# A change to a kernel

A Trainium2 kernel in Tile. Each change is traced through the code before it is run; then its result is given, and at the end why.

## The inputs

From the reference program:

~~~python
D_MODEL = 1024
BATCH = 1
SEQ = 1024
DEPTH = 2
MEM_LEN = 256
Q_BLOCK = 128
MAX_GROUPS = 8
N_BRANCHES = 4
BRANCH_WIDTH = 256
MLA_HEADS = 4
MLA_NOPE = 64
MLA_ROPE = 32
MLA_V = 64
MLA_Q_RANK = 384
MLA_KV_RANK = 256
ROPE_THETA = 10000.0
SB_HEADS = 4
SB_HEAD_DIM = 64
FOX_HEADS = 4
FOX_HEAD_DIM = 64
MEM_HEADS = 4
MEM_HEAD_DIM = 64
MERGE_RANK = 128
RMS_EPS = 1e-6
LN_EPS = 1e-5
DEEPNORM_ALPHA = (2 * DEPTH) ** 0.25
DEEPNORM_BETA = (8 * DEPTH) ** -0.25
IN_SPLITS = (
    MLA_Q_RANK,
    MLA_KV_RANK,
    MLA_ROPE,
    3 * SB_HEADS * SB_HEAD_DIM,
    3 * FOX_HEADS * FOX_HEAD_DIM,
    FOX_HEADS,
    MEM_HEADS * MEM_HEAD_DIM,
    N_BRANCHES * BRANCH_WIDTH,
    MERGE_RANK,
)
IN_WIDTH = sum(IN_SPLITS)
kernel_name = "hybrid_mla_stickbreak_fox_memory_deepnorm"
_drawn_inputs = setup_inputs
def setup_inputs(seed: int = 0) -> dict:
    key = jax.random.key(seed)
    ks = jax.random.split(key, 16)
    f32 = jnp.float32
    def nrm(k, shape, scale):
        return jax.random.normal(k, shape, f32) * scale
    x = nrm(ks[0], (BATCH, SEQ, D_MODEL), 1.0)
    mem = nrm(ks[1], (BATCH, MEM_LEN, D_MODEL), 1.0)
    offsets = jax.random.randint(ks[2], (BATCH, 1), 0, 4096, dtype=jnp.int32)
    positions = (jnp.arange(SEQ, dtype=jnp.int32)[None, :] + offsets).astype(jnp.int32)
    w_in = nrm(ks[3], (DEPTH, D_MODEL, IN_WIDTH), D_MODEL ** -0.5)
    mla_q_norm = 1.0 + nrm(ks[4], (DEPTH, MLA_Q_RANK), 0.02)
    mla_w_qb = nrm(ks[5], (DEPTH, MLA_Q_RANK, MLA_HEADS * (MLA_NOPE + MLA_ROPE)), MLA_Q_RANK ** -0.5)
    mla_kv_norm = 1.0 + nrm(ks[6], (DEPTH, MLA_KV_RANK), 0.02)
    mla_w_kvb = nrm(ks[7], (DEPTH, MLA_KV_RANK, MLA_HEADS * (MLA_NOPE + MLA_V)), MLA_KV_RANK ** -0.5)
    fox_forget_bias = jax.random.uniform(ks[8], (DEPTH, FOX_HEADS), f32, 1.0, 4.0)
    w_mem_kv = nrm(ks[9], (DEPTH, D_MODEL, 2 * MEM_HEADS * MEM_HEAD_DIM), D_MODEL ** -0.5)
    w_merge_up = nrm(ks[10], (DEPTH, MERGE_RANK, N_BRANCHES * D_MODEL), MERGE_RANK ** -0.5)
    w_branch = nrm(ks[11], (DEPTH, N_BRANCHES, BRANCH_WIDTH, D_MODEL), BRANCH_WIDTH ** -0.5 * DEEPNORM_BETA)
    w_out = nrm(ks[12], (DEPTH, D_MODEL, D_MODEL), D_MODEL ** -0.5 * DEEPNORM_BETA)
    ln_gain = 1.0 + nrm(ks[13], (DEPTH, D_MODEL), 0.02)
    ln_bias = nrm(ks[14], (DEPTH, D_MODEL), 0.02)
    return {"x": x, "mem": mem, "positions": positions, "w_in": w_in,
            "mla_q_norm": mla_q_norm, "mla_w_qb": mla_w_qb,
            "mla_kv_norm": mla_kv_norm, "mla_w_kvb": mla_w_kvb,
            "fox_forget_bias": fox_forget_bias, "w_mem_kv": w_mem_kv,
            "w_merge_up": w_merge_up, "w_branch": w_branch, "w_out": w_out,
            "ln_gain": ln_gain, "ln_bias": ln_bias}
def setup_inputs(seed=0):
    import zlib
    import numpy as np
    out = dict(_drawn_inputs(seed))
    spreads = {}
    factors = {'mem': 7.113,
     'mla_q_norm': 8.0,
     'mla_w_qb': 6.643,
     'mla_kv_norm': 8.0,
     'mla_w_kvb': 5.13,
     'fox_forget_bias': 4.014,
     'w_mem_kv': 6.679}
    for name, (base, spread) in spreads.items():
        noise = np.random.default_rng([zlib.crc32(name.encode()), seed]).standard_normal(out[name].shape)
        drawn = base * np.exp(spread * noise) if base else spread * noise
        out[name] = __import__('jax').numpy.asarray(drawn.astype(out[name].dtype))
    for name, factor in factors.items():
        out[name] = (out[name] * factor).astype(out[name].dtype)
    return out
~~~

## The kernel

This version passes the check below.

~~~python
from contextlib import ExitStack
import numpy as np
import concourse.bass as bass
import concourse.tile as tile
from concourse import mybir
from concourse._compat import with_exitstack
from concourse.masks import make_identity
F32 = mybir.dt.float32
F32R = mybir.dt.float32r
I32 = mybir.dt.int32
AF = mybir.ActivationFunctionType
ALU = mybir.AluOpType
AX = mybir.AxisListType
PSUM = bass.MemoryType.PSUM
DRAM = bass.MemoryType.DRAM
P = 128
D = 1024
S = 1024
DEPTH = 2
AHEAD = 2
Q_ORDER = (3, 0, 2, 1)
NB = S // P
KT = D // P
MEM = 256
QR, KVR, ROPE = 384, 256, 32
HALF = 512
BIG = float(2.0**100)
ALPHA = float((2 * DEPTH) ** 0.25)
SB0 = QR + KVR + ROPE
FOX0 = SB0 + 768
FF0 = FOX0 + 768
MQ0 = FF0 + 4
GZ0 = MQ0 + 256
MR0 = GZ0 + 1024
SC64 = 0.125
SC96 = float(np.float32(96.0**-0.5))
TWO_PI = 2.0 * np.pi
ALL = slice(0, P)
def two_pi_parts():
    parts, rest = [], TWO_PI
    for bits in (8, 9, 10):
        e = int(np.floor(np.log2(rest)))
        q = 2.0 ** (e - bits + 1)
        c = np.floor(rest / q) * q
        parts.append(float(c))
        rest -= c
    parts.append(float(np.float32(rest)))
    return parts
@with_exitstack
def decoder_trunk(ctx: ExitStack, tc: tile.TileContext, x, mem, positions, w_in, mla_q_norm, mla_w_qb,
                  mla_kv_norm, mla_w_kvb, fox_forget_bias, w_mem_kv, w_merge_up, w_branch, w_out,
                  ln_gain, ln_bias, out, dump=None):
    nc = tc.nc
    act, dve, pool, pe = nc.scalar, nc.vector, nc.gpsimd, nc.tensor
    cp = ctx.enter_context(tc.tile_pool(name="cp", bufs=1))
    up = ctx.enter_context(tc.tile_pool(name="up", bufs=64))
    wp = ctx.enter_context(tc.tile_pool(name="wp", bufs=7))
    rp = ctx.enter_context(tc.tile_pool(name="rp", bufs=3))
    hp = ctx.enter_context(tc.tile_pool(name="hp", bufs=4))
    tp = ctx.enter_context(tc.tile_pool(name="tp", bufs=2))
    sp = ctx.enter_context(tc.tile_pool(name="sp", bufs=8))
    pst = ctx.enter_context(tc.tile_pool(name="pst", bufs=3, space=PSUM))
    psj = ctx.enter_context(tc.tile_pool(name="psj", bufs=4, space=PSUM))
    psy = ctx.enter_context(tc.tile_pool(name="psy", bufs=1, space=PSUM))
    dp = ctx.enter_context(tc.tile_pool(name="dp", bufs=1, space=DRAM))
    uid = [0]
    def nm(s):
        uid[0] += 1
        return f"{s}_{uid[0]}"
    def U(s, dt=F32R):
        return up.tile([P, HALF], dt, tag="U", name=nm(s))
    def W(s, w=S):
        if w <= HALF:
            return U(s, F32)[:, :w]
        return wp.tile([P, S], F32, tag="W", name=nm(s))[:, :w]
    def TMP(s="tmp"):
        return tp.tile([P, HALF], F32, tag="tmp", name=nm(s))
    def SM(s, n=1):
        return sp.tile([P, 16], F32, tag="sm", name=nm(s))[:, :n]
    def PJ(s="pj"):
        return psj.tile([P, HALF], F32, tag="pj", name=nm(s))
    def PT(s="pt"):
        return pst.tile([P, HALF], F32, tag="pt", name=nm(s))
    def PS(s="sc"):
        return psj.tile([P, HALF], F32, tag="pj", name=nm(s))
    def f(ap):
        return ap.bitcast(F32)
    table_load = [None]
    table_users = []
    def after(later, earlier):
        tc.add_manual_dep(later.ins, earlier.ins.name,
                          mybir.DependencyInfo(mybir.DependencyClass.NoSync, mybir.DependencyReason.DATA), reason="table")
    def tfn(*args, **kw):
        i = act.activation(*args, **kw)
        if table_load[0] is not None:
            after(i, table_load[0])
        table_users.append(i)
    def table(name):
        i = act.preload_act_table_set(name)
        for u in table_users:
            after(i, u)
        table_users.clear()
        table_load[0] = i
    def split_evac(src, h, l, scale=None):
        if scale is None:
            act.copy(h, src)
            dve.tensor_tensor(l, src, f(h), ALU.subtract)
        else:
            act.activation(h, src, AF.Copy, scale=scale)
            dve.scalar_tensor_tensor(l, src, scale, f(h), ALU.mult, ALU.subtract)
    def split_pool(src, h, l):
        pool.tensor_scalar(h, src, 1.0, 1.0, ALU.mult, ALU.mult)
        pool.tensor_tensor(l, src, f(h), ALU.subtract)
    ident = cp.tile([P, P], F32, name="ident")
    make_identity(nc, ident)
    ident_r = cp.tile([P, P], F32R, name="ident_r")
    act.copy(ident_r, ident)
    mask = cp.tile([P, S], F32, name="mask")
    pool.memset(mask, 0.0)
    pool.affine_select(mask[:, S - P:], mask[:, S - P:], [[-1, P]], ALU.is_ge, -BIG, base=0, channel_multiplier=1)
    strict = cp.tile([P, P], F32, name="strict")
    pool.memset(strict, 0.0)
    pool.affine_select(strict, strict, [[-1, P]], ALU.is_gt, -BIG, base=0, channel_multiplier=1)
    strict_r = cp.tile([P, P], F32R, name="strict_r")
    act.copy(strict_r, strict)
    ones = cp.tile([P, P], F32, name="ones")
    pool.memset(ones, 1.0)
    tri = cp.tile([P, P], F32, name="tri")
    pool.affine_select(tri, ones, [[1, P]], ALU.is_ge, 0.0, base=0, channel_multiplier=-1)
    pos_i = cp.tile([P, NB], I32, name="pos_i")
    nc.sync.dma_start(pos_i, positions.rearrange("o (b p) -> p (o b)", p=P), allow_slow_non_contiguous=True)
    pos_f = cp.tile([P, NB], F32, name="pos_f")
    dve.tensor_copy(pos_f, pos_i)
    inv = cp.tile([P, 16], F32, name="inv")
    freqs = (10000.0 ** (-np.arange(0, ROPE, 2, dtype=np.float64) / ROPE)).astype(np.float32)
    for j in range(16):
        pool.memset(inv[:, j:j + 1], float(freqs[j]))
    cosT = cp.tile([P, NB, 16], F32, name="cosT")
    sinT = cp.tile([P, NB, 16], F32, name="sinT")
    ang = wp.tile([P, NB, 16], F32, tag="W", name="ang")
    turns = wp.tile([P, NB, 16], F32, tag="W", name="turns")
    for b in range(NB):
        dve.tensor_scalar(ang[:, b, :], inv, pos_f[:, b:b + 1], 1.0, ALU.mult, ALU.mult)
    parts = two_pi_parts()
    magic = float(1.5 * 2.0**23)
    for dst, shift in ((sinT, 0.0), (cosT, 0.25)):
        dve.tensor_scalar(turns, ang, float(1.0 / TWO_PI), shift, ALU.mult, ALU.add)
        dve.tensor_scalar(turns, turns, magic, 1.0, ALU.add, ALU.mult)
        dve.tensor_scalar(turns, turns, -magic, 1.0, ALU.add, ALU.mult)
        prev = ang
        for c in parts:
            dve.scalar_tensor_tensor(dst, turns, -c, prev, ALU.mult, ALU.add)
            prev = dst
        if shift:
            dve.tensor_scalar(dst, dst, float(TWO_PI * shift), 1.0, ALU.add, ALU.mult)
        dve.tensor_scalar(dst, dst, 3.1415925, -3.1415925, ALU.min, ALU.max)
        tfn(dst, dst, AF.Sin)
    xs = dp.tile([S, D], F32, name="xs")
    ckv_d = dp.tile([S, KVR], F32, name="ckv_d")
    cq_d = dp.tile([QR, S], F32, name="cq_d")
    y_d = dp.tile([2 * KVR, S], F32, name="y_d")
    def rsqrt(dst, m, n):
        t = SM("rs_t", n)
        tfn(t, m, AF.Ln)
        tfn(dst, t, AF.Exp, scale=-0.5)
        dve.tensor_tensor(t, dst, dst, ALU.mult)
        dve.tensor_tensor(t, t, m, ALU.mult)
        dve.tensor_scalar(t, t, -0.5, 1.5, ALU.mult, ALU.add)
        dve.tensor_tensor(dst, dst, t, ALU.mult)
    xT = {}
    def transpose_x(half, tiles):
        for k in range(KT):
            ps = PT("xtp")
            for t in range(4):
                pe.transpose(ps[:, t * P:(t + 1) * P], tiles[t](k), ident)
            h, l = U("xTh"), U("xTl")
            split_evac(ps, h, l)
            xT[(k, half)] = (h, l)
    def wload(src, nk, c0, cols, queue=None):
        v = src.rearrange("(k p) c -> p k c", p=P)
        res = []
        per = HALF // cols
        for k0 in range(0, nk, per):
            n = min(per, nk - k0)
            raw = rp.tile([P, HALF], F32, tag="wr", name=nm("wr"))[:, :n * cols].rearrange("p (k c) -> p k c", c=cols)
            nc.sync.dma_start(raw, v[:, k0:k0 + n, c0:c0 + cols])
            wh = hp.tile([P, HALF], F32R, tag="wh", name=nm("wh"))[:, :n * cols].rearrange("p (k c) -> p k c", c=cols)
            wl = hp.tile([P, HALF], F32R, tag="wl", name=nm("wl"))[:, :n * cols].rearrange("p (k c) -> p k c", c=cols)
            split_pool(raw, wh, wl)
            for k in range(n):
                res.append((wh[:, k, :], wl[:, k, :]))
        return res
    def wload_u(src, nk, c0, cols, tag):
        res = []
        for k in range(nk):
            raw = rp.tile([P, HALF], F32, tag="wr", name=nm("wr"))[:, :cols]
            nc.sync.dma_start(raw, src[k * P:(k + 1) * P, c0:c0 + cols])
            wh, wl = U(tag + "h")[:, :cols], U(tag + "l")[:, :cols]
            split_pool(raw, wh, wl)
            res.append((wh, wl))
        return res
    def passes(ps, stat, mov, nk):
        for k in range(nk):
            (ah, al), (bh, bl) = stat[k], mov[k]
            pe.matmul(ps, ah, bh, start=k == 0, stop=False)
            pe.matmul(ps, ah, bl, start=False, stop=False)
            pe.matmul(ps, al, bh, start=False, stop=k == nk - 1)
            yield
    pending = []
    class Stream:
        def __init__(self):
            self.todo = []
            self.ready = []
            self.pieces = 0
        def add(self, src, nk, c0, cols=P):
            self.todo.append((src, nk, c0, cols))
        def pull(self):
            while self.todo and self.pieces < 2:
                src, nk, c0, cols = self.todo.pop(0)
                n = -(-nk * cols // HALF)
                self.ready.append((n, wload(src, nk, c0, cols)))
                self.pieces += n
        def get(self):
            if not self.ready:
                self.pull()
            n, r = self.ready.pop(0)
            self.pieces -= n
            self.pull()
            return r
    st = Stream()
    def xmov(half):
        return [xT[(k, half)] for k in range(KT)]
    def proj(evac):
        w = st.get()
        for half in range(2):
            ps = PJ()
            yield from passes(ps, w, xmov(half), KT)
            evac(ps, half)
    def stack_pair(dst, scale, order="hl"):
        def evac(ps, half):
            a, b = U("opA"), U("opB")
            for t, r0 in ((a, 0), (b, 64)):
                lo = 64 - r0
                act.activation(t[r0:r0 + 64, :], ps[r0:r0 + 64, :], AF.Copy, scale=scale)
                dve.scalar_tensor_tensor(t[lo:lo + 64, :], ps[r0:r0 + 64, :], scale, f(t[r0:r0 + 64, :]),
                                         ALU.mult, ALU.subtract)
            dst[0].append(a)
            dst[1].append(b)
        return evac
    def v_from_T(vT, nblk):
        v = []
        for b0 in range(0, nblk, 4):
            n = min(4, nblk - b0)
            ps = PT("vtp")
            for b in range(n):
                pe.transpose(ps[:, b * P:(b + 1) * P], vT[b0 // 4][:, b * P:(b + 1) * P], ident)
            for b in range(0, n, 2):
                t = U("v").rearrange("p (b h c) -> p b h c", b=2, h=2)
                s = ps[:, b * P:(b + 2) * P].rearrange("p (b h c) -> p b h c", b=2, h=2)
                act.copy(t[:, :, :, 0:64], s)
                dve.tensor_tensor(t[:, :, :, 64:128], s, f(t[:, :, :, 0:64]), ALU.subtract)
                v += [t[:, 0], t[:, 1]]
        return v
    def stream_qkv(base, pair):
        for i in range(3):
            st.add(w_in_l[0], KT, base + 256 * i + pair * P)
    def pair_qkv(op, scale):
        op["q"], op["k"] = ([], []), ([], [])
        yield from proj(stack_pair(op["q"], scale))
        yield from proj(stack_pair(op["k"], 1.0))
        vT = [None, None]
        def evac(ps, half):
            vT[half] = U("vT", F32)
            act.copy(vT[half], ps)
        yield from proj(evac)
        op["v"] = v_from_T(vT, NB)
        yield
    def swapped(q, head, qg):
        s2 = tp.tile([P, 256], F32R, tag="s2", name=nm("s2"), bufs=3)
        src = q[head][qg // 2][:, (qg % 2) * 256:(qg % 2) * 256 + 256]
        nc.sync.dma_start(f(s2[0:64, :]), f(src[64:128, :]))
        nc.sync.dma_start(f(s2[64:128, :]), f(src[0:64, :]))
        return s2
    class Unit:
        def __init__(self, op, head, qg, kind, aux=None):
            self.op, self.head, self.qg, self.kind, self.aux = op, head, qg, kind, aux
            self.p = []
        def prep(self):
            self.s2 = swapped(self.op["q"], self.head, self.qg)
        def qk(self, o, i, kk, c0, n, diagonal):
            op, h, qg = self.op, self.head, self.qg
            c = (qg % 2) * 256 + i * P
            sbm = self.kind == "sb" and diagonal
            mla = self.kind == "mla"
            pe.matmul(o, op["q"][h][qg // 2][:, c:c + P], kk, start=True, stop=False)
            pe.matmul(o, self.s2[:, i * P:(i + 1) * P], kk, start=False, stop=not (mla or sbm))
            if mla:
                pe.matmul(o, op["qpe"][h][qg // 2][:, c:c + P], op["kpe"][c0 // HALF][:, :n], start=False, stop=True)
            if sbm:
                pe.matmul(o[:, n - P:n], ident_r, strict_r, start=False, stop=True)
        def scores(self):
            op, h = self.op, self.head
            if self.kind == "mem":
                ps = PS()
                for i in range(2):
                    self.qk(ps[:, i * MEM:(i + 1) * MEM], i, op["k"][h], 0, MEM, False)
                yield
                v3 = ps.rearrange("p (i k) -> p i k", i=2)
                mx = SM("mx", 2)
                dve.tensor_reduce(mx, v3, AX.X, ALU.max, negate=True)
                p = W("p", HALF)
                sm = SM("sm", 2)
                for i in range(2):
                    tfn(p[:, i * MEM:(i + 1) * MEM], ps[:, i * MEM:(i + 1) * MEM], AF.Exp,
                        bias=mx[:, i:i + 1], accum_out=sm[:, i:i + 1])
                dve.reciprocal(sm, sm)
                for i in range(2):
                    pool.tensor_scalar(p[:, i * MEM:(i + 1) * MEM], p[:, i * MEM:(i + 1) * MEM], sm[:, i:i + 1], 1.0,
                                       ALU.mult, ALU.mult)
                    self.p.append(p[:, i * MEM:(i + 1) * MEM])
                return
            for i in range(2):
                qb = 2 * self.qg + i
                w = (qb + 1) * P
                if self.kind == "sb":
                    rt, nt, lt = W("rt", w), W("nt", w), W("lt", w)
                else:
                    p = W("p", w)
                    bias = mask[:, S - w:]
                    mx, sm = SM("mx", 2), SM("sm")
                if self.kind == "fox":
                    ckb, c_nat, hg = self.aux()
                    pool.tensor_scalar(p, ckb[:, :w], -1.0, c_nat[:, qb, hg:hg + 1], ALU.mult, ALU.add)
                    pool.affine_select(p[:, w - P:], p[:, w - P:], [[-1, P]], ALU.is_ge, -BIG, base=0, channel_multiplier=1)
                    bias = p
                for c0 in range(0, w, HALF):
                    n = min(HALF, w - c0)
                    ps = PS()[:, :n]
                    c = slice(c0, c0 + n)
                    self.qk(ps, i, op["k"][h][c0 // HALF][:, :n], c0, n, c0 + n == w)
                    yield
                    if self.kind == "sb":
                        act.copy(nt[:, c], ps)
                    else:
                        dve.tensor_tensor_reduce(out=p[:, c], in0=ps, in1=bias[:, c], scale=-1.0,
                                                 scalar=mx[:, 0:1] if c0 else 3.0e38, op0=ALU.add, op1=ALU.min,
                                                 accum_out=mx[:, 1:2] if c0 else mx[:, 0:1])
                if self.kind == "sb":
                    dve.tensor_scalar(lt.bitcast(I32), nt.bitcast(I32), 0x7FFFFFFF, None, ALU.bitwise_and)
                    dve.tensor_scalar(rt, nt, 0.0, 1.0, ALU.max, ALU.mult)
                    tfn(lt, lt, AF.Exp, scale=-1.0)
                    tfn(lt, lt, AF.Ln, bias=1.0)
                    dve.tensor_tensor_scan(lt[:, ::-1], rt[:, ::-1], lt[:, ::-1], 0.0, ALU.add, ALU.add)
                    dve.tensor_tensor(nt, nt, lt, ALU.subtract)
                    tfn(nt, nt, AF.Exp)
                    self.p.append(nt)
                    continue
                mx = mx[:, 1:2] if w > HALF else mx[:, 0:1]
                tfn(p, p, AF.Exp, bias=mx, scale=-1.0, accum_out=sm)
                dve.reciprocal(sm, sm)
                pool.tensor_scalar(p, p, sm, 1.0, ALU.mult, ALU.mult)
                self.p.append(p)
        def chunks(self):
            if self.kind == "mem":
                return [[(0, 0, 0), (1, 1, 0)]]
            g = self.qg
            return [[(2 * j, 0, 0), (2 * j + 1, 1, 0)] for j in range(g)] + [[(2 * g, 1, 0), (2 * g + 1, 0, 1)]]
        def values(self):
            chs = self.chunks()
            y = psy.tile([P, HALF], F32, tag="y", name=nm("y"))[:, :256]
            held = []
            def av(j):
                ph, pl = held[j]
                seq = [(b, s, q0, ph) for b, s, q0 in chs[j]] + [(b, s, q0, pl) for b, s, q0 in reversed(chs[j])]
                for n, (b, s, q0, src) in enumerate(seq):
                    pe.matmul(y[:, q0 * P:256], self.op["v"][b][:, self.head, :], src[:, s * 256 + q0 * P:s * 256 + 256],
                              start=j == 0 and n == 0, stop=j == len(chs) - 1 and n == len(seq) - 1)
            for j, ch in enumerate(chs):
                pt = PT()
                lo = HALF
                for b, s, q0 in ch:
                    for i in range(q0, 2):
                        c = s * 256 + i * P
                        lo = min(lo, c)
                        pe.transpose(pt[:, c:c + P], self.p[i][:, b * P:(b + 1) * P], ident)
                ph = tp.tile([P, HALF], F32R, tag="ph", name=nm("ph"))
                pl = tp.tile([P, HALF], F32R, tag="pl", name=nm("pl"))
                split_evac(pt[:, lo:], ph[:, lo:], pl[:, lo:])
                held.append((ph, pl))
                yield
                if j:
                    av(j - 1)
                    yield
            av(len(chs) - 1)
            yt = self.op["y"][self.qg // 2]
            c = (self.qg % 2) * 256
            r0 = 64 * self.head
            t = TMP("yc")
            act.copy(t[r0:r0 + 64, :256], y[64 - r0:128 - r0, :])
            dve.tensor_tensor(yt[r0:r0 + 64, c:c + 256], y[r0:r0 + 64, :], t[r0:r0 + 64, :256], ALU.add)
            yield
    def chain(*gens):
        for g in gens:
            yield from g
    def weave(main, side, every):
        for n, _ in enumerate(main):
            yield
            if n % every == every - 1:
                next(side, None)
        yield from side
    def drain(g):
        for _ in g:
            pass
    def steps(g, n):
        for _ in range(n):
            if next(g, 0) == 0:
                return
    flight = []
    def flush():
        for u in flight:
            drain(u.values())
        flight.clear()
    def run(units, filler, total):
        order = list(units)
        gaps = sum(len(u.chunks()) * 2 + (1 if u.kind == "mem" else 2 + 2 * (u.qg // 2)) for u in units)
        done = [0, 0]
        def gap():
            done[0] += 1
            want = done[0] * total // gaps
            steps(filler, want - done[1])
            done[1] = want
        for i, u in enumerate(order):
            if i == 0:
                u.prep()
            if i + 1 < len(order):
                order[i + 1].prep()
            for _ in u.scores():
                gap()
            flight.append(u)
            if len(flight) > AHEAD:
                for _ in flight.pop(0).values():
                    gap()
        drain(filler)
    w_in_l = [None]
    def x_tiles(src, half):
        tiles = []
        for t in range(4):
            hs = []
            r = (half * 4 + t) * P
            xt = W("xn")
            nc.sync.dma_start(xt, src[r:r + P, :])
            tiles.append(lambda k, xt=xt: xt[:, k * P:(k + 1) * P])
        return tiles
    transpose_x(0, x_tiles(x[0], 0))
    late_x = [lambda: transpose_x(1, x_tiles(x[0], 1))]
    wA = []
    def load_wA(layer, k1):
        for k in range(len(wA), k1):
            raw = rp.tile([P, HALF], F32, tag="wr", name=nm("wr"))[:, :292]
            nc.sync.dma_start(raw[:, :288], w_in[layer, k * P:(k + 1) * P, QR:QR + 288])
            nc.sync.dma_start(raw[:, 288:292], w_in[layer, k * P:(k + 1) * P, FF0:FF0 + 4])
            wh, wl = U("wAh")[:, :292], U("wAl")[:, :292]
            split_pool(raw, wh, wl)
            wA.append((wh, wl))
    for layer in range(DEPTH):
        w_in_l[0] = w_in[layer]
        last_layer = layer == DEPTH - 1
        xsrc = x[0] if layer == 0 else xs
        table("natural_log_exp_and_others")
        load_wA(layer, KT)
        stream_qkv(FOX0, 0)
        st.pull()
        ckv = [U("ckv", F32).rearrange("p (b c) -> p b c", b=2) for _ in range(4)]
        kpn = tp.tile([P, NB, ROPE], F32, tag="kpn", name=nm("kpn"), bufs=1)
        fn = tp.tile([P, NB, 4], F32, tag="fn", name=nm("fn"), bufs=1)
        ssk = SM("ssk", NB)
        for b in range(NB):
            if b == 4:
                late_x.pop()()
            ps = PJ("pA")
            toks = [tuple(t[:, (b % 4) * P:(b % 4) * P + P] for t in xT[(k, b // 4)]) for k in range(KT)]
            drain(passes(ps[:, :292], toks, wA, KT))
            act.copy(ckv[b // 2][:, b % 2, :], ps[:, :256])
            dve.tensor_copy(kpn[:, b, :], ps[:, 256:288])
            dve.tensor_copy(fn[:, b, :], ps[:, 288:292])
            junk = TMP("junk")
            dve.tensor_tensor_reduce(out=junk[:, :256], in0=ckv[b // 2][:, b % 2, :], in1=ckv[b // 2][:, b % 2, :], scale=1.0,
                                     scalar=0.0, op0=ALU.mult, op1=ALU.add, accum_out=ssk[:, b:b + 1])
        wA.clear()
        fb = tp.tile([P, 4], F32, tag="fb", name=nm("fb"), bufs=1)
        nc.sync.dma_start(fb, fox_forget_bias[layer].partition_broadcast(P))
        for h in range(4):
            dve.tensor_scalar(fn[:, :, h], fn[:, :, h], fb[:, h:h + 1], 1.0, ALU.add, ALU.mult)
        lf = tp.tile([P, NB, 4], F32, tag="lf", name=nm("lf"), bufs=1)
        act.activation(lf, fn, AF.Abs)
        tfn(lf, lf, AF.Exp, scale=-1.0)
        tfn(lf, lf, AF.Ln, bias=1.0)
        dve.tensor_scalar(fn, fn, 0.0, 1.0, ALU.min, ALU.mult)
        dve.tensor_tensor(lf, fn, lf, ALU.subtract)
        ps = PT("cum")
        lff = lf.rearrange("p b h -> p (b h)")
        pe.matmul(ps[:, 0:32], tri, lff, start=True, stop=True)
        pe.matmul(ps[:, 64:96], ones, lff, start=True, stop=True)
        c_nat = tp.tile([P, NB, 4], F32, tag="cn", name=nm("cn"), bufs=1)
        pre = tp.tile([P, NB, 4], F32, tag="pre", name=nm("pre"), bufs=1)
        tot = ps[:, 64:96].rearrange("p (b h) -> p b h", h=4)
        dve.memset(pre[:, 0, :], 0.0)
        for b in range(1, NB):
            dve.tensor_tensor(pre[:, b, :], tot[:, b - 1, :], pre[:, b - 1, :], ALU.add)
        dve.tensor_tensor(c_nat, ps[:, 0:32].rearrange("p (b h) -> p b h", h=4), pre, ALU.add)
        rk = SM("rk", NB)
        dve.tensor_scalar(ssk, ssk, 1.0 / KVR, 1e-6, ALU.mult, ALU.add)
        rsqrt(rk, ssk, NB)
        for b in range(NB):
            pool.tensor_scalar(ckv[b // 2][:, b % 2, :], ckv[b // 2][:, b % 2, :], rk[:, b:b + 1], 1.0, ALU.mult, ALU.mult)
            if b % 2:
                nc.sync.dma_start(ckv_d[(b - 1) * P:(b + 1) * P, :].rearrange("(b p) c -> p b c", p=P), ckv[b // 2])
        del ckv
        rot = tp.tile([P, NB, ROPE], F32, tag="rot", name=nm("rot"), bufs=1)
        rt2 = tp.tile([P, NB, 16], F32, tag="rt2", name=nm("rt2"), bufs=1)
        def rope(dst, src, cs, sn, t, mul):
            x1, x2 = src[..., 0:16], src[..., 16:32]
            mul(dst[..., 0:16], x1, cs, ALU.mult)
            mul(t, x2, sn, ALU.mult)
            mul(dst[..., 0:16], dst[..., 0:16], t, ALU.subtract)
            mul(dst[..., 16:32], x1, sn, ALU.mult)
            mul(t, x2, cs, ALU.mult)
            mul(dst[..., 16:32], dst[..., 16:32], t, ALU.add)
        rope(rot, kpn, cosT, sinT, rt2, pool.tensor_tensor)
        def ckb_for(hg):
            t = W("ckb")
            for half in range(2):
                ps = PS("ckp")
                for b in range(4):
                    pe.transpose(ps[:, b * P:(b + 1) * P], c_nat[:, 4 * half + b, hg:hg + 1].broadcast_to((P, P)), ident)
                act.copy(t[:, half * HALF:(half + 1) * HALF], ps)
            return t
        def fox_units(op, pair):
            us = []
            for h in range(2):
                cell = []
                def aux(h=h, cell=cell):
                    if not cell:
                        cell.append(ckb_for(2 * pair + h))
                    return cell[0], c_nat, 2 * pair + h
                us += [Unit(op, h, g, "fox", aux) for g in Q_ORDER]
            return us
        def new_op():
            return {"y": [U("y", F32), U("y", F32)]}
        def units(op, kind):
            return [Unit(op, h, g, kind) for h in range(2) for g in Q_ORDER]
        ys = {}
        fox = [{}, {}]
        sb = [{}, {}]
        mr = [None, None]
        def evac_mr(ps, half):
            mr[half] = U("mr", F32)
            act.copy(mr[half], ps)
        gq = tp.tile([P, 3], F32, tag="gq", name=nm("gq"), bufs=1)
        gk = tp.tile([P, 2], F32, tag="gk", name=nm("gk"), bufs=1)
        nc.sync.dma_start(gq, mla_q_norm[layer].rearrange("(k p) -> p k", p=P), allow_slow_non_contiguous=True)
        nc.sync.dma_start(gk, mla_kv_norm[layer].rearrange("(k p) -> p k", p=P), allow_slow_non_contiguous=True)
        cq = [[None, None] for _ in range(3)]
        sq = [None, None]
        def cq_proj():
            for i in range(3):
                def evac(ps, half):
                    t = U("cq", F32)
                    act.copy(t, ps)
                    cq[i][half] = t
                    if i == 0:
                        sq[half] = U("sq", F32)
                        pool.tensor_tensor(sq[half], t, t, ALU.mult)
                    else:
                        q2 = TMP("q2")
                        pool.tensor_tensor(q2, t, t, ALU.mult)
                        pool.tensor_tensor(sq[half], sq[half], q2, ALU.add)
                yield from proj(evac)
        def cq_norm():
            ss = SM("ssq", NB)
            ps = PT("ssp")
            for b in range(NB):
                pe.matmul(ps[:, 2 * b:2 * b + 1], sq[b // 4][:, (b % 4) * P:(b % 4) * P + P], ones[:, 0:1], start=True, stop=True)
            dve.tensor_scalar(ss, ps[:, 0:16].rearrange("p (b t) -> p b t", t=2)[:, :, 0], 1.0 / QR, 1e-6, ALU.mult, ALU.add)
            yield
            rq = SM("rq", NB)
            rsqrt(rq, ss, NB)
            yield
            yield
            for half in range(2):
                ps = PT("rqb")
                for b in range(4):
                    c = 4 * half + b
                    pe.transpose(ps[:, b * P:(b + 1) * P], rq[:, c:c + 1].broadcast_to((P, P)), ident)
                for i in range(3):
                    t = cq[i][half]
                    dve.scalar_tensor_tensor(t, t, gq[:, i:i + 1], ps, ALU.mult, ALU.mult)
                    nc.sync.dma_start(cq_d[i * P:(i + 1) * P, half * HALF:(half + 1) * HALF], t)
                yield
        mo = [{}, {}]
        def mem_prep():
            m2 = []
            for b in range(2):
                t = W("memn")
                nc.sync.dma_start(t, mem[0, b * P:(b + 1) * P, :])
                m2.append(t)
            memT = []
            for k0 in range(0, KT, 2):
                ps = PT("mtp")
                for k in range(2):
                    for b in range(2):
                        pe.transpose(ps[:, k * 256 + b * P:k * 256 + (b + 1) * P], m2[b][:, (k0 + k) * P:(k0 + k + 1) * P], ident)
                h, l = U("memh"), U("meml")
                split_evac(ps, h, l)
                for k in range(2):
                    memT.append((h[:, k * 256:(k + 1) * 256], l[:, k * 256:(k + 1) * 256]))
                yield
            for pair in range(2):
                w = st.get()
                ps = PJ("mk")
                yield from passes(ps[:, :MEM], w, memT, KT)
                a = U("mk")
                ks = (a[:, 0:MEM], a[:, MEM:])
                for t, r0 in zip(ks, (0, 64)):
                    lo = 64 - r0
                    act.copy(t[r0:r0 + 64, :], ps[r0:r0 + 64, :MEM])
                    dve.tensor_tensor(t[lo:lo + 64, :], ps[r0:r0 + 64, :MEM], f(t[r0:r0 + 64, :]), ALU.subtract)
                mo[pair]["k"] = ks
                w = st.get()
                ps = PJ("mv")
                yield from passes(ps[:, :MEM], w, memT, KT)
                t = TMP("mvT")
                act.copy(t[:, :MEM], ps[:, :MEM])
                mo[pair]["v"] = v_from_T([t], 2)
                yield
        gt = {}
        def gate(n, pair):
            def evac(ps, half):
                t = U("gate", F32)
                tfn(t, ps, AF.Tanh, scale=0.5)
                dve.scalar_tensor_tensor(t, t, 1.0, ps, ALU.add, ALU.mult)
                if (n, pair) in ys:
                    y = ys[(n, pair)][half]
                    pool.tensor_tensor(y, y, t, ALU.mult)
                    if n != 2:
                        r = (0 if n == 1 else KVR) + pair * P
                        nc.sync.dma_start(y_d[r:r + P, half * HALF:(half + 1) * HALF], y)
                        ys[(n, pair)][half] = None
                else:
                    gt[(n, pair, half)] = t
            yield from proj(evac)
        drain(pair_qkv(fox[0], SC64))
        stream_qkv(FOX0, 1)
        stream_qkv(SB0, 0)
        fox[0].update(new_op())
        ys[(2, 0)] = fox[0]["y"]
        run(fox_units(fox[0], 0), pair_qkv(fox[1], SC64), 49)
        fox[1].update(new_op())
        ys[(2, 1)] = fox[1]["y"]
        stream_qkv(SB0, 1)
        run(fox_units(fox[1], 1), pair_qkv(sb[0], SC64), 49)
        sb[0].update(new_op())
        ys[(1, 0)] = sb[0]["y"]
        st.add(w_in_l[0], KT, MR0)
        for i in range(3):
            st.add(w_in_l[0], KT, i * P)
        run(units(sb[0], "sb"), chain(pair_qkv(sb[1], SC64), proj(evac_mr)), 66)
        sb[1].update(new_op())
        ys[(1, 1)] = sb[1]["y"]
        for pair in range(2):
            st.add(w_mem_kv[layer], KT, pair * P)
            st.add(w_mem_kv[layer], KT, 256 + pair * P)
        for pair in range(2):
            mo[pair]["q"] = ([], [])
            st.add(w_in_l[0], KT, MQ0 + pair * P)
        run(units(sb[1], "sb"), chain(cq_proj(), weave(mem_prep(), cq_norm(), 5)), 92)
        for n, pair in ((2, 0), (2, 1), (1, 0), (1, 1), (3, 0), (3, 1), (0, 0), (0, 1)):
            st.add(w_in_l[0], KT, GZ0 + n * 256 + pair * P)
        drain(proj(stack_pair(mo[0]["q"], SC64)))
        table("exp_and_others")
        for pair in range(2):
            mo[pair].update(new_op())
        run(units(mo[0], "mem") + units(mo[1], "mem"), chain(proj(stack_pair(mo[1]["q"], SC64)), gate(2, 0), gate(2, 1), gate(1, 0), gate(1, 1)), 80)
        for pair in range(2):
            ys[(3, pair)] = mo[pair]["y"]
        flush()
        drain(chain(gate(3, 0), gate(3, 1)))
        wkv_h, wkv_l = [], []
        for k in range(2):
            raw = rp.tile([P, HALF], F32, tag="wr", name=nm("wr"))
            nc.sync.dma_start(raw, mla_w_kvb[layer, k * P:(k + 1) * P, :])
            h, l = U("wkvh"), U("wkvl")
            sv = raw.rearrange("p (h t c) -> p t h c", h=4, t=2)
            hv, lv = (t.rearrange("p (t h c) -> p t h c", t=2, h=4) for t in (h, l))
            split_pool(sv, hv, lv)
            wkv_h.append(h)
            wkv_l.append(l)
        ckvT = {}
        for half in range(2):
            cks = []
            for b in range(0, 4, 2):
                t = U("ckv", F32).rearrange("p (b c) -> p b c", b=2)
                r = (4 * half + b) * P
                nc.sync.dma_start(t, ckv_d[r:r + 2 * P, :].rearrange("(b p) c -> p b c", p=P))
                cks += [t[:, 0], t[:, 1]]
            for k in range(2):
                ps = PT("ckT")
                for b in range(4):
                    pe.transpose(ps[:, b * P:(b + 1) * P], cks[b][:, k * P:(k + 1) * P], ident)
                h, l = U("ckTh"), U("ckTl")
                split_evac(ps, h, l, gk[:, k:k + 1])
                ckvT[(k, half)] = (h, l)
        del cks
        t4 = wp.tile([P, NB, 4, ROPE], F32R, tag="W", name=nm("t4"))
        rotb = rot.unsqueeze(2).broadcast_to((P, NB, 2, ROPE))
        act.copy(t4[:, :, 0:2, :], rotb)
        dve.tensor_tensor(t4[:, :, 2:4, :], rotb, f(t4[:, :, 0:2, :]), ALU.subtract)
        kpe = []
        for half in range(2):
            ps = PT("kpT")
            for b in range(4):
                pe.transpose(ps[:, b * P:(b + 1) * P], f(t4[:, 4 * half + b]).rearrange("p a c -> p (a c)"), ident)
            t = U("kpe")
            act.copy(t, ps)
            kpe.append(t)
        drain(chain(gate(0, 0), gate(0, 1)))
        xT.clear()
        ml = [{"q": ([], []), "k": ([], [])} for _ in range(2)]
        def wsl(h, l, n, c0):
            return [(h[k][:, c0:c0 + P], l[k][:, c0:c0 + P]) for k in range(n)]
        def mla_k(pair):
            for half in range(2):
                ps = PJ()
                yield from passes(ps, wsl(wkv_h, wkv_l, 2, pair * P), [ckvT[(k, half)] for k in range(2)], 2)
                stack_pair(ml[pair]["k"], 1.0)(ps, half)
        def mla_v(pair):
            vT = []
            for half in range(2):
                ps = PJ()
                yield from passes(ps, wsl(wkv_h, wkv_l, 2, 256 + pair * P), [ckvT[(k, half)] for k in range(2)], 2)
                t = U("vT", F32)
                act.copy(t, ps)
                vT.append(t)
            ml[pair]["v"] = v_from_T(vT, NB)
            yield
        qpe = [[], [], [], []]
        def mla_q(half):
            cqT = []
            for k in range(3):
                t = U("cq", F32)
                nc.sync.dma_start(t, cq_d[k * P:(k + 1) * P, half * HALF:(half + 1) * HALF])
                h, l = U("cqh"), U("cql")
                split_evac(t, h, l)
                cqT.append((h, l))
            for pair in range(2):
                ps = PJ()
                yield from passes(ps, wsl(wq_h, wq_l, 3, pair * P), cqT, 3)
                stack_pair(ml[pair]["q"], SC96)(ps, half)
            ps = PJ("qpe")
            for b in range(4):
                toks = [tuple(t[:, b * P:(b + 1) * P] for t in cqT[k]) for k in range(3)]
                yield from passes(ps[:, b * P:(b + 1) * P], toks, wsl(wq_h, wq_l, 3, 256), 3)
            src = ps.rearrange("p (b h c) -> p b h c", b=4, h=4)
            qr = TMP("qr").rearrange("p (b h c) -> p b h c", b=4, h=4)
            qt = TMP("qt")[:, :256].rearrange("p (b h c) -> p b h c", b=4, h=4)
            cs, sn = (t[:, 4 * half:4 * half + 4].unsqueeze(2).broadcast_to((P, 4, 4, 16)) for t in (cosT, sinT))
            rope(qr, src, cs, sn, qt, dve.tensor_tensor)
            pool.tensor_scalar(qr, qr, SC96, 1.0, ALU.mult, ALU.mult)
            t4s = []
            for b2 in range(2):
                t4 = wp.tile([P, 2, 4, 4, ROPE], F32R, tag="W", name=nm("qt4"))
                for b in range(2):
                    t = t4[:, b]
                    qb_ = qr[:, 2 * b2 + b].unsqueeze(2).broadcast_to((P, 4, 2, ROPE))
                    act.copy(t[:, :, 0::2, :], qb_)
                    dve.tensor_tensor(t[:, :, 1::2, :], qb_, f(t[:, :, 0::2, :]), ALU.subtract)
                    t4s.append(t)
            yield
            for h in range(4):
                pt = PT("qpT")
                for b in range(4):
                    pe.transpose(pt[:, b * P:(b + 1) * P], f(t4s[b][:, h]).rearrange("p a c -> p (a c)"), ident)
                o = U("qpe")
                act.copy(o, pt)
                qpe[h].append(o)
            yield
        drain(chain(mla_k(0), mla_v(0), mla_k(1), mla_v(1)))
        del ckvT, wkv_h, wkv_l, t4
        wq_h, wq_l = [], []
        for k in range(3):
            raw = rp.tile([P, HALF], F32, tag="wr", name=nm("wr"))
            nc.sync.dma_start(raw[:, :384], mla_w_qb[layer, k * P:(k + 1) * P, :])
            h, l = U("wqh"), U("wql")
            sv = raw[:, :384].rearrange("p (h c) -> p h c", h=4)
            for c0, c1, d0 in ((0, 64, 0), (64, 96, 256)):
                n = 4 * (c1 - c0)
                hv, lv = (t[:, d0:d0 + n].rearrange("p (h c) -> p h c", h=4) for t in (h, l))
                split_pool(sv[:, :, c0:c1], hv, lv)
            wq_h.append(h)
            wq_l.append(l)
        drain(chain(mla_q(0), mla_q(1)))
        del wq_h, wq_l
        for pair in range(2):
            ml[pair]["kpe"] = kpe
            ml[pair]["qpe"] = [qpe[2 * pair], qpe[2 * pair + 1]]
        del kpe, qpe
        yb = {}
        def split_y(n):
            for pair in range(2):
                for half in range(2):
                    y = ys[(n, pair)][half]
                    if y is None:
                        y = U("y", F32)
                        r = (0 if n == 1 else KVR) + pair * P
                        nc.sync.dma_start(y, y_d[r:r + P, half * HALF:(half + 1) * HALF])
                    h, l = U("ybh"), U("ybl")
                    split_evac(y, h, l, 0.25)
                    yb[(n, pair, half)] = (h, l)
                del ys[(n, pair)]
        acc = {}
        merged = {}
        def stream_merge(n):
            for ct in range(KT):
                if ct % 2 == 0:
                    st.add(w_merge_up[layer], 1, n * D + ct * P, 2 * P)
                    st.add(w_branch[layer, n], 2, ct * P, 2 * P)
        def merge(n, first, final):
            if first:
                for half in range(2):
                    h, l = U("mrh"), U("mrl")
                    split_evac(mr[half], h, l)
                    mr[half] = (h, l)
            split_y(n)
            for ct in range(KT):
                if ct % 2 == 0:
                    wu2, wb2 = st.get(), st.get()
                wu, wb = ([tuple(t[:, (ct % 2) * P:(ct % 2) * P + P] for t in w) for w in w2] for w2 in (wu2, wb2))
                for half in range(2):
                    pg = PJ("pg")
                    drain(passes(pg, wu, [mr[half]], 1))
                    t = TMP("mg")
                    tfn(t, pg, AF.Tanh, scale=0.5)
                    yield
                    pb = PJ("pb")
                    drain(passes(pb, wb, [yb[(n, pr, half)] for pr in range(2)], 2))
                    if first:
                        acc[(ct, half)] = U("acc", F32)
                        dve.scalar_tensor_tensor(acc[(ct, half)], t, 1.0, pb, ALU.add, ALU.mult)
                    else:
                        a = acc[(ct, half)]
                        dve.scalar_tensor_tensor(t, t, 1.0, pb, ALU.add, ALU.mult)
                        dve.tensor_tensor(a, a, t, ALU.add)
                        if final:
                            h, l = U("mgh"), U("mgl")
                            split_evac(a, h, l)
                            merged[(ct, half)] = (h, l)
                            del acc[(ct, half)]
                    yield
            for pr in range(2):
                for half in range(2):
                    del yb[(n, pr, half)]
        for n in (2, 1, 3):
            stream_merge(n)
        for pair in range(2):
            ml[pair].update(new_op())
        mg = chain(merge(2, True, False), merge(1, False, False), merge(3, False, False))
        run(units(ml[0], "mla") + units(ml[1], "mla"), mg, 96)
        flush()
        stream_merge(0)
        for pair in range(2):
            for half in range(2):
                y = ml[pair]["y"][half]
                pool.tensor_tensor(y, y, gt[(0, pair, half)], ALU.mult)
            ys[(0, pair)] = ml[pair]["y"]
        gt.clear()
        drain(merge(0, False, True))
        del mr
        table("natural_log_exp_and_others")
        gb = []
        for src in (ln_gain, ln_bias):
            t = W("lnp")
            nc.sync.dma_start(t, src[layer].partition_broadcast(P))
            gb.append(t)
        stats = tp.tile([P, NB, 2, 6], F32, tag="bst", name=nm("bst"), bufs=1)
        res = {}
        nat = {}
        def ln(t):
            mv = SM("mv", 2)
            dve.bn_aggr(mv, stats[:, t])
            m = SM("var", 1)
            dve.tensor_scalar(m, mv[:, 1:2], 1e-5, 1.0, ALU.add, ALU.mult)
            r = SM("rstd", 1)
            rsqrt(r, m, 1)
            o = W("xo")
            for half in range(2):
                c = slice(half * HALF, half * HALF + HALF)
                dve.tensor_scalar(o[:, c], res[(t, half)], mv[:, 0:1], r, ALU.subtract, ALU.mult)
                del res[(t, half)]
            pool.tensor_tensor(o, o, gb[0], ALU.mult)
            dve.tensor_tensor(o, o, gb[1], ALU.add)
            dst = out[0] if last_layer else xs
            nc.sync.dma_start(dst[t * P:(t + 1) * P, :], o)
            nat[t] = o
        for col in range(2):
            wo = wload_u(w_out[layer], KT, col * HALF, HALF, "wo")
            for t in range(NB):
                xr = U("xr", F32)
                nc.sync.dma_start(xr, xsrc[t * P:(t + 1) * P, col * HALF:(col + 1) * HALF])
                ps = PJ("po")
                toks = [tuple(m[:, (t % 4) * P:(t % 4) * P + P] for m in merged[(k, t // 4)]) for k in range(KT)]
                drain(passes(ps, toks, wo, KT))
                r = U("res", F32)
                dve.scalar_tensor_tensor(r, xr, ALPHA, ps, ALU.mult, ALU.add)
                dve.bn_stats(stats[:, t, col], r)
                res[(t, col)] = r
                if col:
                    ln(t)
                    if t == 4 and not last_layer:
                        transpose_x(0, [lambda k, o=nat[i]: o[:, k * P:(k + 1) * P] for i in range(4)])
                        for i in range(4):
                            del nat[i]
                    if t == 6 and not last_layer:
                        load_wA(layer + 1, 6)
            del wo
        if not last_layer:
            late_x.append(lambda n4=[nat[i] for i in range(4, 8)]:
                          transpose_x(1, [lambda k, o=o: o[:, k * P:(k + 1) * P] for o in n4]))
        nat.clear()
        merged.clear()
_INS = ("x", "mem", "positions", "w_in", "mla_q_norm", "mla_w_qb", "mla_kv_norm", "mla_w_kvb", "fox_forget_bias",
        "w_mem_kv", "w_merge_up", "w_branch", "w_out", "ln_gain", "ln_bias")
def kernel(**inputs):
    import concourse.bacc as bacc
    from concourse.bass_utils import run_bass_kernel_spmd
    nc = bacc.Bacc("TRN2", target_bir_lowering=False, num_devices=1)
    arrays, args = {}, []
    for name in _INS:
        a = np.ascontiguousarray(inputs[name])
        arrays[f"in_{name}_dram"] = a
        args.append(nc.dram_tensor(f"in_{name}_dram", a.shape, mybir.dt.from_np(a.dtype), kind="ExternalInput").ap())
    args.append(nc.dram_tensor("out_0_dram", (1, S, D), F32, kind="ExternalOutput").ap())
    with tile.TileContext(nc) as tc:
        decoder_trunk(tc, *args)
    r = run_bass_kernel_spmd(nc, [arrays], core_ids=[0])
    return r.results[0]["out_0_dram"]
~~~

## The check

Each version is built for the chip and then run in the instruction-level simulator with its race detector on. The run must end, and the outputs must be finite and agree with the reference within bounds. A version can fail by a data race, a semaphore race, a deadlock, NaN or inf, wrong values, a read of memory that it has not written, or a refusal by the build. The simulator fills memory that was never written with NaN and refuses most reads of bytes that still belong to an earlier tile. Tile gives a tile its slot at its first write; tiles of one tag take their slots in the order in which the code first writes them, while other ready work may be reordered; a deadlock over slots is found when the kernel is built. The race detector takes semaphore waits and drains, with what follows from them, as order. Queue order serves between TensorE's matmuls and transposes, except in the row-tile case below; on another engine it does not order a compute instruction's write after an earlier compute instruction's read, whatever the distance. It also counts as data races, when nothing orders them, two engines on one PSUM bank and 32-partition quadrant, reads included; two matmuls from different row tiles of one tiling mode into one bank and quadrant; and two Pool instructions in which different Q7 cores both read or both write the same 16 partitions, the cores being counted from each operand's start partition. A wait on an engine's compute instruction covers its earlier compute instructions. Most reads of SBUF or PSUM bytes last written under another tensor's name are refused, padding included.

## Change 1, to the kernel above

~~~diff
--- before.py
+++ after.py
@@ -18,6 +18,7 @@
 S = 1024
 DEPTH = 2
 AHEAD = 2
+LAG = 2
 Q_ORDER = (3, 0, 2, 1)
 NB = S // P
 KT = D // P
@@ -53,15 +54,15 @@
     nc = tc.nc
     act, dve, pool, pe = nc.scalar, nc.vector, nc.gpsimd, nc.tensor
     cp = ctx.enter_context(tc.tile_pool(name="cp", bufs=1))
-    up = ctx.enter_context(tc.tile_pool(name="up", bufs=64))
+    up = ctx.enter_context(tc.tile_pool(name="up", bufs=62))
     wp = ctx.enter_context(tc.tile_pool(name="wp", bufs=7))
     rp = ctx.enter_context(tc.tile_pool(name="rp", bufs=3))
     hp = ctx.enter_context(tc.tile_pool(name="hp", bufs=4))
     tp = ctx.enter_context(tc.tile_pool(name="tp", bufs=2))
     sp = ctx.enter_context(tc.tile_pool(name="sp", bufs=8))
-    pst = ctx.enter_context(tc.tile_pool(name="pst", bufs=3, space=PSUM))
+    pst = ctx.enter_context(tc.tile_pool(name="pst", bufs=2, space=PSUM))
     psj = ctx.enter_context(tc.tile_pool(name="psj", bufs=4, space=PSUM))
-    psy = ctx.enter_context(tc.tile_pool(name="psy", bufs=1, space=PSUM))
+    psy = ctx.enter_context(tc.tile_pool(name="psy", bufs=2, space=PSUM))
     dp = ctx.enter_context(tc.tile_pool(name="dp", bufs=1, space=DRAM))
     uid = [0]
     def nm(s):
@@ -367,14 +368,6 @@
             return [[(2 * j, 0, 0), (2 * j + 1, 1, 0)] for j in range(g)] + [[(2 * g, 1, 0), (2 * g + 1, 0, 1)]]
         def values(self):
             chs = self.chunks()
-            y = psy.tile([P, HALF], F32, tag="y", name=nm("y"))[:, :256]
-            held = []
-            def av(j):
-                ph, pl = held[j]
-                seq = [(b, s, q0, ph) for b, s, q0 in chs[j]] + [(b, s, q0, pl) for b, s, q0 in reversed(chs[j])]
-                for n, (b, s, q0, src) in enumerate(seq):
-                    pe.matmul(y[:, q0 * P:256], self.op["v"][b][:, self.head, :], src[:, s * 256 + q0 * P:s * 256 + 256],
-                              start=j == 0 and n == 0, stop=j == len(chs) - 1 and n == len(seq) - 1)
             for j, ch in enumerate(chs):
                 pt = PT()
                 lo = HALF
@@ -383,22 +376,33 @@
                         c = s * 256 + i * P
                         lo = min(lo, c)
                         pe.transpose(pt[:, c:c + P], self.p[i][:, b * P:(b + 1) * P], ident)
-                ph = tp.tile([P, HALF], F32R, tag="ph", name=nm("ph"))
-                pl = tp.tile([P, HALF], F32R, tag="pl", name=nm("pl"))
+                ph = tp.tile([P, HALF], F32R, tag="ph", name=nm("ph"), bufs=LAG + 1)
+                pl = tp.tile([P, HALF], F32R, tag="pl", name=nm("pl"), bufs=LAG + 1)
                 split_evac(pt[:, lo:], ph[:, lo:], pl[:, lo:])
-                held.append((ph, pl))
                 yield
-                if j:
-                    av(j - 1)
+                products.append((self, j, len(chs), ch, ph, pl))
+                if len(products) > LAG:
+                    product()
                     yield
-            av(len(chs) - 1)
+        def add_heads(self):
+            y = self.y
             yt = self.op["y"][self.qg // 2]
             c = (self.qg % 2) * 256
             r0 = 64 * self.head
             t = TMP("yc")
             act.copy(t[r0:r0 + 64, :256], y[64 - r0:128 - r0, :])
             dve.tensor_tensor(yt[r0:r0 + 64, c:c + 256], y[r0:r0 + 64, :], t[r0:r0 + 64, :256], ALU.add)
-            yield
+    products = []
+    def product():
+        u, j, n_ch, ch, ph, pl = products.pop(0)
+        if j == 0:
+            u.y = psy.tile([P, HALF], F32, tag="y", name=nm("y"))[:, :256]
+        seq = [(b, s, q0, ph) for b, s, q0 in ch] + [(b, s, q0, pl) for b, s, q0 in reversed(ch)]
+        for n, (b, s, q0, src) in enumerate(seq):
+            pe.matmul(u.y[:, q0 * P:256], u.op["v"][b][:, u.head, :], src[:, s * 256 + q0 * P:s * 256 + 256],
+                      start=j == 0 and n == 0, stop=j == n_ch - 1 and n == len(seq) - 1)
+        if j == n_ch - 1:
+            u.add_heads()
     def chain(*gens):
         for g in gens:
             yield from g
@@ -420,6 +424,8 @@
         for u in flight:
             drain(u.values())
         flight.clear()
+        while products:
+            product()
     def run(units, filler, total):
         order = list(units)
         gaps = sum(len(u.chunks()) * 2 + (1 if u.kind == "mem" else 2 + 2 * (u.qg // 2)) for u in units)
~~~

### Trace

1. Hunks in order.
 - `LAG = 2` is new.
 - `up` goes 64 → 62 slots of 2 KiB per partition.
 - `pst` goes 3 → 2 banks and `psy` 1 → 2, with `psj` staying at 4.
 - `values()` loses `y`, `held` and `av`. Tags `ph`/`pl` get `bufs=LAG + 1`, which is 3.
 - Each chunk goes on a global `products` list, and `product()` runs once more than LAG are queued.
 - `add_heads` adds the halves into `yt` after a unit's last product.
 - `flush` drains `products`.

2. Space. SBUF changes by -2 U slots and +1 `ph` and +1 `pl`, all 2 KiB, so the sum is unchanged. PSUM is 2 + 4 + 2 = 8 banks. It fits.

3. Are values still right? `product()` pops first in, first out. For j = 0 it takes a new `y` with `start=True`, and one unit's chunks are consecutive in the list, so only one accumulation is open. `ph` tiles: two are queued when a third is written, and three slots serve. `gate(1, 1)` starts at filler step 65 of 80 in the mem run, long after the sb products. `gate(3, 0)` and the final `ys[(0, pair)]` come after `flush()`, whose `while products` empties the list. Values hold.

4. U at the layer's end, `t == 7`, col 1. Live are `merged` half 1 with 16, `wo` 16, `xT` half 0 with 16, `wA` 6 × 2 = 12, `res[(7, 0)]` 1 and `xr` 1, making 62. `r` is written after the matmuls that end `merged` and `wo`. Exactly 62 suffices here.

5. First sb run, head 1, unit qg 1, second block. `xT` 32, y tiles 6, sb[0] v 4 (the last tile is kept by unit 3's queued last chunk), q and k 2, sb[1] 12, `mr` 1, older `nt` 2, and the new `nt`, `nt`, `lt`, `rt` 4: total 63. Is this fatal? The older unit's transposes need only a PT slot, no U, and none is blocked ahead of them. They may go early and free two. It closes, but shows that the program relies on PT work passing a blocked U write.

6. Second sb run: `run(units(sb[1], "sb"), chain(cq_proj(), weave(mem_prep(), cq_norm(), 5)), 92)`. There are 64 gaps, and gap g brings the filler to g·92//64. Head 0 uses gaps 1–32: 4 + 6 + 2 + 4 + 4 + 8 + 2 + 2. Head 1's qg 3 scores are gaps 33–36, with filler targets 47, 48, 50, 51. `cq_proj` has 48 yields, so step 49 makes the first `memh`/`meml`, step 50 the second, step 51 the third (gap 36), and step 52 the fourth (gap 37).

7. Live U before step 49's memory tiles:
 - `xT` 32, needed by the later gates.
 - `mr` 2.
 - fox y 4 and sb[0] y 2, together 6.
 - sb[1] v 4.
 - head 1's q and k 4 (head 0's are finished).
 - `nt` of head 0's qg 1 unit, still in flight, 2.
 - `cq` 6 and `sq` 2.

 Sum: 58. The sb[1] y tiles are not yet written: the queue holds unit 3's last chunk and unit 0's only chunk, so neither `add_heads` has run. After two memory pairs the count is 62, all slots. The third pair's `split_evac(ps, h, l)` has no slot.

8. What can free a slot? The third `mtp` tile has been transposed and holds one of two PT slots until its evacuation. PT order next is: chunk 0 of head 0's qg 2 unit, before gap 37, then the fourth `mtp`. Chunk 0 uses the second slot, goes to the third `ph`/`pl`, and releases it. The fourth `mtp` takes that slot, and its evacuation waits behind the third pair for U. Both PT slots are now held by tiles waiting for U.

9. Do U releases exist without PT?
 - `sq` ends at `ps = PT("ssp")`, step 54, which needs PT.
 - `cq` ends after `PT("rqb")`.
 - The in-flight `nt` ends with its transposes, PT.
 - v is needed by head 1's values, PT.
 - The queued products free no v tile, since head 1 still reads all of them. They lead to `yt` writes, which need U themselves.
 - q and k of half 1 end with head 1's qg 2 scores. Those need `pj` slots after `mk` (needs the missing memory pairs), two score tiles of qg 0 whose `act.copy(nt[:, c], ps)` needs U, and `mv`. All four `pj` slots are taken first.

 No release remains, so the cycle closes.

10. Does this count fit the passing code? There the y tiles of sb[1] are written, so 60, and two memory pairs give 64 of 64; the third pair is also blocked. But the third PT slot stays free past the two `mtp` tiles. Chunks 1 and `ssp` use it, `sq` frees two slots, and the third pair proceeds. The third PT bank was what carried it.

11. Remaining places. `psy` with two banks: halves of `y` are read by ScalarE then VectorE on one tile, and same-bank accesses of two engines are ordered by the framework. The fewer yields in the first run after a flush (two chunks with one yield) are made up by `drain(filler)`.

12. Weighing. Values, space and ordering hold. The slot cycle between U and PT in the second sb run of layer 0 follows from first-write order within each tag and is met on every schedule. The build should report a deadlock. The uncertain part is the exact U count: one pair fewer live would let it through.

Verdict before the run: it deadlocks (chance of passing: 14 in 100).

### Result

The version deadlocked.

~~~text
DeadlockException: Deadlock detected!
Tile gq_2358_9875 (needed by I-9877, InstDMACopy from kernel.py::567) is waiting for a slot of tag 'gq' of pool 'tp' (bufs=1); all of that tag's slots are held by gq_119_697.
Tile gk_2359_9876 (needed by I-9878, InstDMACopy from kernel.py::568) is waiting for a slot of tag 'gk' of pool 'tp' (bufs=1); all of that tag's slots are held by gk_120_698.
Tile memh_892_3960 (needed by I-3962, InstTensorCopy from kernel.py::107) is waiting for a slot of tag 'U' of pool 'up' (bufs=62); all of that tag's slots are held by cq_783_3499, cq_801_3574, cq_823_3665, cq_838_3745, cq_860_3830, cq_880_3923, memh_885_3937, memh_888_3946, meml_886_3938, meml_889_3947, mr_737_3303, mr_754_3389, nt_857_3824, nt_864_3848, opB_581_2632, opB_606_2738, opB_632_2852, opB_651_2945, sq_784_3501, sq_802_3576, v_703_3169, v_704_3172, v_706_3180, v_707_3183, xTh_100_518, xTh_12_197, xTh_15_206, xTh_18_215, xTh_21_224, xTh_24_233, xTh_27_242, xTh_6_179, xTh_79_455, xTh_8 [cut]
Tile y_918_4064 (needed by I-4065, InstMatmult from kernel.py::402) is waiting for a slot of tag 'y' of pool 'psy' (bufs=2); all of that tag's slots are held by y_851_3788, y_913_4042.
Tile ssp_909_4014 (needed by I-4015, InstMatmult from kernel.py::589) is waiting for a slot of tag 'pt' of pool 'pst' (bufs=2); all of that tag's slots are held by mtp_891_3955, mtp_897_3981.
Tile sc_953_4211 (needed by I-4212, InstMatmult from kernel.py::296) is waiting for a slot of tag 'pj' of pool 'psj' (bufs=4); all of that tag's slots are held by mk_906_4002, mv_933_4110, sc_925_4089, sc_937_4125.
Tile wh_955_4216 (needed by I-4218, InstTensorScalarPtr from kernel.py::113) is waiting for a slot of tag 'wh' of pool 'hp' (bufs=4); all of that tag's slots are held by wh_844_3758, wh_904_3998, wh_928_4100, wh_931_4106.
[cut]
~~~

## Trying a fix

Steps 7 to 9 found this: `memh_892` waits on `up` (62 slots), while `mtp_891` and `mtp_897` hold both `pst` banks and `ssp_909` waits behind them. A repair must let `cq_norm` release `sq` and `cq` before memory tiles claim U, leaving PSUM as changed.

~~~diff
--- before.py
+++ after.py
@@ -680,5 +680,5 @@
             mo[pair]["q"] = ([], [])
             st.add(w_in_l[0], KT, MQ0 + pair * P)
-        run(units(sb[1], "sb"), chain(cq_proj(), weave(mem_prep(), cq_norm(), 5)), 92)
+        run(units(sb[1], "sb"), chain(cq_proj(), cq_norm(), mem_prep()), 92)
         for n, pair in ((2, 0), (2, 1), (1, 0), (1, 1), (3, 0), (3, 1), (0, 0), (0, 1)):
             st.add(w_in_l[0], KT, GZ0 + n * 256 + pair * P)
~~~

With `ssp` and both `rqb` tiles ahead of every `mtp`, eight U tiles leave first: 50 stay, eight memory tiles and two y tiles make 60. Unit qg 0's third scratch tile would be number 63, but the two older `nt` leave through transposes that need no U. The filler takes about 91 steps of 92. The mla run reaches about 62 near gap 32 and the layer's end 62, so a later miscount is the main risk. Chance of passing: 75 in 100.

The patched version passed the check.

The run confirms that the reordered line removes the slot cycle with `bufs=62`, `LAG`, two `pst` and two `psy` banks kept; the patched version was not run on a chip. It does not confirm the forecast's live counts. The patch cures the fault and gives up only weaving `cq_norm` into `mem_prep`; `weave` now has no caller. "A repair must let" is too strong: by step 7 the first two memory pairs still fit, so by that count `ssp` need only get its bank before `mtp_891` and `mtp_897` hold both; such an order was not run.

## Why change 1 failed

The check's text gives the deciding rule: a slot is given at a tile's first write, in code order within its tag. So a PT tile whose use would free U cannot overtake earlier PT tiles whose evacuation waits for U once these hold all of the tag's slots, as `mtp_891` and `mtp_897` hold both here. The same filler line stands in the first kernel, where 64 U slots and a third PT bank protected it, likely by letting `ssp` through.

On a chip. The build stops while the instructions are being ordered, so no program exists and nothing reaches a chip.

The trace in hindsight. Steps 6 to 9 decided it and hold: filler targets 47, 48, 50, 51 for gaps 33 to 36, `ssp` at step 54, and 58 live tiles plus 4 giving 62. The printed part of the message bears out the `cq`, `sq`, `mr`, `nt`, `opB` and `v` counts and exactly two memory pairs; the y entries fall in the cut part. The doubt in step 12 about "the exact U count" is settled for the failing version. Step 5's 63 tiles closed on possible reordering, and the build did get past that run. Step 10's account of the passing schedule is an inference: the first kernel passes, but no printed message shows its slots.

To carry over. When a change takes a slot from a shared SBUF tag or a bank from a PSUM tag, count live tiles at the fullest point of each woven phase. Then check whether the tile whose write would lead to a release must queue behind tiles waiting for the full tag.
